# A change to a kernel

A Trainium2 kernel in Tile for eight cores. Each change is traced through the code before it is run; then its result is given, and at the end why.

## The inputs

From the reference program:

~~~python
D_MODEL = 1024
BATCH = 1
SEQ = 512
DEPTH = 2
CHUNK = 64
Q_BLOCK = 128
HEAD_DIM = 64
FOX_HEADS = 4
SB_HEADS = 4
SWA_HEADS = 8
SWA_KV_HEADS = 1
SWA_GROUP = SWA_HEADS // SWA_KV_HEADS
SWA_WINDOW = 128
WINDOW_CHUNKS = SWA_WINDOW // CHUNK
D_MIX = (FOX_HEADS + SB_HEADS + SWA_HEADS) * HEAD_DIM
FOX_W = FOX_HEADS * HEAD_DIM
SB_W = SB_HEADS * HEAD_DIM
SWA_W = SWA_HEADS * HEAD_DIM
SWA_KV_W = SWA_KV_HEADS * HEAD_DIM
IN_SPLITS = (FOX_W, FOX_W, FOX_W, FOX_HEADS, SB_W, SB_W, SB_W, SWA_W, SWA_KV_W, SWA_KV_W)
IN_COLS = sum(IN_SPLITS)
D_FF = 4 * D_MODEL
NUM_BUCKETS = 32
MAX_DISTANCE = 128
EPS = 1e-6
kernel_name = "hymba_style_fox_stickbreak_swa_sink_block"
_drawn_inputs = setup_float32
def setup_float32(seed: int = 0) -> dict:
    key = jax.random.key(0)
    ks = jax.random.split(key, 16)
    f32 = jnp.float32
    def gain(k, shape):
        return 1.0 + 0.02 * jax.random.normal(k, shape, f32)
    return {
        "x": jax.random.normal(ks[0], (BATCH, SEQ, D_MODEL), f32),
        "attn_norm_g": gain(ks[1], (DEPTH, D_MODEL)),
        "w_in": jax.random.normal(ks[2], (DEPTH, D_MODEL, IN_COLS), f32) * D_MODEL ** -0.5,
        "b_forget": jax.random.uniform(ks[3], (DEPTH, FOX_HEADS), f32, minval=1.0, maxval=4.0),
        "fox_q_norm_g": gain(ks[4], (DEPTH, HEAD_DIM)),
        "fox_k_norm_g": gain(ks[5], (DEPTH, HEAD_DIM)),
        "swa_q_norm_g": gain(ks[6], (DEPTH, HEAD_DIM)),
        "swa_k_norm_g": gain(ks[7], (DEPTH, HEAD_DIM)),
        "swa_sinks": 0.5 * jax.random.normal(ks[8], (DEPTH, SWA_HEADS), f32),
        "rel_bias": 0.5 * jax.random.normal(ks[9], (NUM_BUCKETS, SWA_HEADS), f32),
        "group_norm_g": gain(ks[10], (DEPTH, D_MIX)),
        "w_out": jax.random.normal(ks[11], (DEPTH, D_MIX, D_MODEL), f32) * D_MIX ** -0.5,
        "mlp_norm_g": gain(ks[12], (DEPTH, D_MODEL)),
        "w_up": jax.random.normal(ks[13], (DEPTH, D_MODEL, D_FF), f32) * D_MODEL ** -0.5,
        "w_down": jax.random.normal(ks[14], (DEPTH, D_FF, D_MODEL), f32) * D_FF ** -0.5,
    }
def setup_float32(seed=0):
    import zlib
    import numpy as np
    out = dict(_drawn_inputs(seed))
    spreads = {}
    factors = {'fox_q_norm_g': 8.0,
     'fox_k_norm_g': 7.959,
     'swa_q_norm_g': 5.359,
     'swa_k_norm_g': 5.168,
     'swa_sinks': 64.0,
     'group_norm_g': 3.053,
     'mlp_norm_g': 2.999}
    for name, (base, spread) in spreads.items():
        noise = np.random.default_rng([zlib.crc32(name.encode()), seed]).standard_normal(out[name].shape)
        drawn = base * np.exp(spread * noise) if base else spread * noise
        out[name] = jnp.asarray(drawn.astype(out[name].dtype))
    for name, factor in factors.items():
        out[name] = (out[name] * factor).astype(out[name].dtype)
    return out
def setup_inputs():
    return {k: jnp.asarray(v).astype(jnp.bfloat16) for k, v in setup_float32(0).items()}
~~~

## The kernel

This version passes the check below. Parts that the changes do not touch are left out, as marked.

~~~python
import math
import numpy as np
import ml_dtypes
import concourse.bass as bass
from concourse import mybir
AF = mybir.ActivationFunctionType
ALU = mybir.AluOpType
AX = mybir.AxisListType
BF = mybir.dt.bfloat16
HF = mybir.dt.float16
F32 = mybir.dt.float32
GROUPS = [list(range(8))]
NEG = -1e30
EPS = 1e-6
L = 2
def input_shard_spec():
    ax = ("core_a", "core_b", "hbm")
    return {"x": (None, ax, None), "w_up": (None, None, ax), "w_down": (None, ax, None)}
def _bucket(rel):
    half, max_exact = 16, 8
    side = np.where(rel > 0, half, 0)
    n = np.abs(rel)
    n_large = np.maximum(n, max_exact).astype(np.float32)
    large = max_exact + (
        np.log(n_large / np.float32(max_exact)).astype(np.float32)
        / np.float32(math.log(128 / max_exact))
        * np.float32(half - max_exact)
    ).astype(np.int32)
    large = np.minimum(large, half - 1)
    return side + np.where(n < max_exact, n, large)
# ... lines 31 to 62 left out
def kernel(tc, ins, outs):
# ... lines 64 to 71 left out
    tab_d = nc.dram_tensor("tab", [8, 192], BF, kind="Internal")
    def bc(ap, shape):
        return ap.to_broadcast(shape)
    with (
# ... lines 76 to 79 left out
    ):
        nc.scalar.preload_act_table_set("natural_log_exp_and_others")
        def ps(name, dt=F32):
            n = 512 if dt == F32 else 1024
            return pp.tile([128, n], dt, tag="b", name=name)
        def big8(name, shape):
            t = bigp.tile([128, 4096], HF, tag="big8", name=name)
            a = t[0:shape[0], :]
            if len(shape) == 3:
                return a.rearrange("p (a b) -> p a b", a=shape[1])
            return a.rearrange("p (a b c) -> p a b c", a=shape[1], b=shape[2])
        mm = nc.tensor.matmul
        act = nc.scalar.activation
        tt = nc.vector.tensor_tensor
        stt = nc.vector.scalar_tensor_tensor
        cb = sb.tile([128, big.shape[1]], BF, name="cb")
        cfm = sb.tile([128, 2], F32, name="cfm")
        oneh = sb.tile([32, 192], BF, name="oneh_s")
        xo = sb.tile([64, 1024], BF, name="xo")
        rel = sb.tile([32, 8], BF, name="rel")
        G = sb.tile([16, 128], BF, name="grow")
        G1 = sb.tile([32, 128], BF, name="grow1")
        G2 = sb.tile([4, 128], BF, name="grow2")
        sk = sb.tile([128, 2, 2], BF, name="sk")
        W = [sb.tile([128, 8, 385], BF, name=f"w_in{l}") for l in range(L)]
        WO = [sb.tile([128, 8, 1024], BF, name=f"w_o{l}") for l in range(L)]
        WU = [sb.tile([128, 8, 512], BF, name=f"w_u{l}") for l in range(L)]
        WD = [sb.tile([128, 4, 1024], BF, name=f"w_d{l}") for l in range(L)]
        base = pid * 64 + is_sb * 516
        hd4 = pid % 4
        def load_w_in(l):
            src = ins["w_in"][l]
            r = []
            for dst, off, n in (
                (0, base, 64), (64, pid * 64 + 1540, 64), (128, base + 256, 64),
                (192, 2052, 128), (320, base + 512, 64), (384, hd4 + 768, 1),
            ):
                sl = src[:, bass.ds(off, n)] if not isinstance(off, int) else src[:, off:off + n]
                r.append(nc.sync.dma_start(out=W[l][:, :, dst:dst + n], in_=sl.rearrange("(k p) c -> p k c", p=128)))
            return r
# ... lines 120 to 125 left out
        for i, nm in enumerate(("fox_q_norm_g", "fox_k_norm_g")):
            nc.sync.dma_start(out=G2[2 * i:2 + 2 * i, 0:64], in_=ins[nm][:, :])
        for i, nm in enumerate(("swa_q_norm_g", "swa_k_norm_g")):
# ... lines 129 to 137 left out
        def after(dmas, ins_):
            for d in dmas:
                tc.add_manual_dep(d.ins, ins_.ins.name, mybir.DependencyInfo(
                    mybir.DependencyClass.Sync, mybir.DependencyReason.DATA), reason="load order")
        def load_wo(l):
            return [nc.sync.dma_start(
                out=WO[l][64 * h:64 * h + 64, 4 * q:4 * q + 4, :],
                in_=ins["w_out"][l, 512 * h + 256 * q:512 * h + 256 * q + 256, :].rearrange("(r p) c -> p r c", p=64))
                for q in range(2) for h in range(2)]
        def load_mlp(l):
            r = []
            for q in range(2):
                r.append(nc.sync.dma_start(out=WU[l][:, 4 * q:4 * q + 4, :], in_=ins["w_up"][l, 512 * q:512 * q + 512, :].rearrange("(k p) f -> p k f", p=128)))
            for q in range(2):
                r.append(nc.sync.dma_start(out=WD[l][:, 2 * q:2 * q + 2, :], in_=ins["w_down"][l, 256 * q:256 * q + 256, :].rearrange("(k p) f -> p k f", p=128)))
            return r
        def cst(k):
            o, n = offs[k]
            return cb[:, o:o + n]
        anti, ones, cpre = cst("anti"), cst("ones"), cst("cpre")
        identity = sb.tile([128, 128], BF, name="identity")
        nc.gpsimd.memset(identity[:], 1.0)
        nc.gpsimd.affine_select(identity[:], identity[:], pattern=[[-1, 128]], compare_op=ALU.is_equal, fill=0.0, base=0, channel_multiplier=1)
        ident = identity[:]
        eps_t = sb.tile([128, 1], F32, name="eps_t")
        nc.vector.memset(eps_t[:], EPS)
        epsc = eps_t[:, 0:1]
        onef = sb.tile([1, 1], F32, name="onef")
        nc.vector.memset(onef[:], 1.0)
        def mean_sq(x, name):
            xsq = wk.tile([128, 8, 64], BF, name="xsq")
            act(xsq[:], x[:], AF.Square)
            pS = ps("pS")
            for c in range(8):
                mm(pS[:, 0:64], cst("mean"), xsq[:, c, :], start=(c == 0), stop=(c == 7), skip_group_check=True)
            mean_col(pS, xsq)
            return pS
        def mean_col(pS, xsq):
            for c in range(8):
                for h in range(2):
                    mm(pS[64 * h:64 * h + 64, 64:65], xsq[:, c, :], cst("mean")[:, 0:1], start=(c == 0), stop=(c == 7), skip_group_check=True)
        def row_scale(pS, name):
            ln = sb.tile([128, 64], F32, name="ln" + name)
            act(ln[:], pS[:, 0:64], AF.Ln, bias=epsc)
            al = sb.tile([128, 64], F32, name="al" + name)
            act(al[:], ln[:], AF.Exp, scale=-0.5)
            nc.vector.tensor_scalar(al[:], al[:], 1.0, None, ALU.min)
            return ln, al
        def row_col(pS, name):
            c = sb.tile([128, 1], F32, name="ac" + name)
            act(c[:], pS, AF.Ln, bias=epsc)
            act(c[:], c[:], AF.Exp, scale=-1.0)
            nc.vector.tensor_scalar(c[:], c[:], 1.0, None, ALU.min)
            return c
        def scaled_ms(pS, al2, name):
            so = sb.tile([128, 1], F32, name="so" + name)
            stt(so[:], pS, EPS, al2[:], ALU.add, ALU.mult)
            return so
        def send_rows(dst, x, c0, c1, gidx, al):
            for c in range(c0, c1):
                stt(dst[:, c, :], x[:, c, :], gcol[:, gidx + c:gidx + c + 1], al[:], ALU.mult, ALU.mult)
        xres = sb.tile([128, 8, 64], F32, name="xres")
        gcol = sb.tile([128, 48], F32, name="gcol")
        sqx = wk.tile([64, 1024], BF, name="sqx")
        ms0 = sb.tile([128, 1], F32, name="ms0")
        act(sqx[:], xo[:], AF.Square, scale=1.0 / 32, accum_out=ms0[0:64, :])
        act(ms0[64:128, :], ms0[0:64, :], AF.Copy)
        l0 = sb.tile([128, 1], F32, name="l0")
        act(l0[0:64, :], ms0[0:64, :], AF.Ln, bias=epsc[0:64, :])
        a0 = sb.tile([128, 1], F32, name="a0")
        act(a0[0:64, :], l0[0:64, :], AF.Exp, scale=-0.5)
        nc.vector.tensor_scalar(a0[0:64, :], a0[0:64, :], 1.0, None, ALU.min)
        xsc = sb.tile([64, 1024], HF, name="xsc")
# ... lines 211 to 218 left out
        sX = sb.tile([128, 8], F32, name="sX")
        xgX = sb.tile([128, 8, 64], HF, name="xgX")
# ... lines 221 to 231 left out
        pt = ps("pxo", BF)
# ... lines 233 to 236 left out
        dga = sb.tile([64, 64], F32, name="dga")
        nc.vector.tensor_scalar(dga[:], ident[0:64, 0:64], a0[0:64, 0:1], None, ALU.mult)
        onesf = sb.tile([64, 128], F32, name="onesf")
        nc.vector.memset(onesf[:], 1.0)
        mm(pa[:, 0:64], onesf[:], dga[:], start=True, stop=True)
        al = sb.tile([128, 64], F32, name="alx")
# ... lines 243 to 245 left out
        gA = sb.tile([128, 2], F32, name="gA")
        gB = sb.tile([128, 2], F32, name="gB")
        nc.vector.tensor_copy(gA[:], pg[:, 0:2])
        tt(gB[:], gA[:], pg[:, 2:4], ALU.mult)
        nc.vector.tensor_scalar(gA[:], gB[:], cfm[:, 0:1], cfm[:, 1:2], ALU.mult, ALU.add)
        nc.vector.tensor_scalar(gA[:], gA[:], 0.125, None, ALU.mult)
        skf = sb.tile([128, 2, 2], F32, name="skf")
        nc.vector.tensor_copy(skf[:], sk[:])
        RT = sb.tile([128, 4, 386], HF, name="RT")
        RW = RT[:, :, 0:384].rearrange("p j (g d) -> p j g d", g=6)
        VE = sb.tile([128, 4, 64], HF, name="VE")
        nc.gpsimd.memset(VE[:], 0.0)
        BR = sb.tile([128, 2, 128], BF, name="BR")
        pt = ps("ptab")
        mm(pt[0:8, 0:192], rel[:, :], oneh[:, :], start=True, stop=True)
        tab_s = sb.tile([8, 192], BF, name="tab_s")
        nc.vector.tensor_copy(tab_s[:], pt[0:8, 0:192])
        nc.sync.dma_start(out=tab_d[:, :], in_=tab_s[:])
        def toep_ap(start, np_, nf):
            a = tab_d[bass.ds(pid, 1), start:start + nf]
            return bass.AP(a.tensor, a.offset, [[1, np_], [1, nf]])
        nc.sync.dma_start(out=BR[0:64, 1, :], in_=toep_ap(0, 64, 128))
        nc.sync.dma_start(out=BR[64:128, 1, 0:64], in_=toep_ap(64, 64, 64))
# ... lines 269 to 271 left out
        late = load_wo(0) + load_mlp(0)
        pg = ps("pg3", BF)
        nc.tensor.transpose(pg[:, 0:32], G1[:, :], ident[0:32, 0:32])
        nc.vector.tensor_copy(gcol[:, 16:48], pg[:, 0:32])
        def warm(n):
            t = ps("warm")
            for _ in range(n):
                mm(t[:], cb[:, 0:128], cb[:, 0:512], start=True, stop=True, skip_group_check=True)
        def normed(l, pj, sgat, QT, KT, norm, gates, early):
            T = wk.tile([128, 4, 5], F32, name="T")
            sc = wk.tile([128, 4], F32, name="sc")
            rs = wk.tile([128, 4], F32, name="rs")
            for h in range(2):
                r = slice(64 * h, 64 * h + 64)
                nc.gpsimd.tensor_scalar(sc[r], sgat[r, h::2], EPS, None, ALU.mult)
                act(rs[r], sgat[r, h::2], AF.Ln)
            act(rs[:], rs[:], AF.Exp, scale=-0.5)
            sq = wk.tile([128, 4, 256], F32, name="sq")
            ng = len(norm)
            g0, gs = norm[0], norm[1] - norm[0]
            def squares(j):
                act(sq[:, j, :], pj[j][:, 0:256], AF.Square, scale=0.125)
                v = sq[:, j, :].rearrange("p (g d) -> p g d", g=4)
                nc.vector.tensor_reduce(T[:, j, g0::gs][:, 0:ng] if gs > 1 else T[:, j, 0:4], v[:, g0::gs] if gs > 1 else v, AX.X, ALU.add)
            def values(j):
                act(RT[:, j, 256:385], pj[j][:, 256:385], AF.Copy, scale=rs[:, j:j + 1])
            def scales(j0):
                t = T[:, j0:j0 + 2, 0:4]
                t = t if gs == 1 else t[:, :, g0::gs]
                tt(t, t, bc(sc[:, j0:j0 + 2].unsqueeze(2), [128, 2, ng]), ALU.add)
                act(t, t, AF.Ln)
                act(t, t, AF.Exp, scale=-0.5)
                if ng < 4:
                    nc.vector.tensor_copy(T[:, j0:j0 + 2, 0:4:2], bc(rs[:, j0:j0 + 2].unsqueeze(2), [128, 2, 2]))
            def turn(j):
                tt(RW[:, j, 0:4, :], pj[j][:, 0:256].rearrange("p (g d) -> p g d", g=4), bc(T[:, j, 0:4].unsqueeze(2), [128, 4, 64]), ALU.mult)
                pt = ps("pqk")
                for i in range(2):
                    mm(pt[:, 128 * i:128 * i + 128], RW[:, j, 2 * i:2 * i + 2, :], ident, start=True, stop=True, skip_group_check=True)
                r = slice(128 * j, 128 * j + 128)
                act(KT[:, r], pt[:, 128:256], AF.Copy)
                if j % 2:
                    act(QT[:, r], pt[:, 0:128], AF.Copy, scale=gA[:, l:l + 1])
                else:
                    nc.vector.tensor_scalar(QT[:, r], pt[:, 0:128], gA[:, l:l + 1], None, ALU.mult)
            warm(8)
            squares(0)
            values(0)
            squares(1)
            values(1)
            with tc.high_priority():
                scales(0)
            squares(2)
            squares(3)
            with tc.high_priority():
                scales(2)
            values(2)
            values(3)
            with tc.high_priority():
                gates()
            turn(0)
            turn(1)
            early()
            turn(2)
            turn(3)
            nc.gpsimd.tensor_copy(VE[0:64, :, :], RW[0:64, :, 4, :])
            nc.gpsimd.tensor_copy(VE[64:128, 1:4, :], RW[64:128, 0:3, 4, :])
        def swa_logits(QT, KT):
            zr = ps("zr")
            mm(zr[:, 0:128], anti, BR[:, 0, :], start=True, stop=False, skip_group_check=True)
            mm(zr[:, 128:512], anti, bc(BR[:, 1:2, :], [128, 3, 128]), start=False, stop=False, skip_group_check=True)
            for c in range(8):
                j, o = c // 2, c % 2
                q = QT[64:128, 64 * c:64 * c + 64]
                if o:
                    mm(zr[64:128, 128 * j:128 * j + 128], q, KT[64:128, 64 * c - 64:64 * c + 64], start=False, stop=True, skip_group_check=True)
                else:
                    mm(zr[0:64, 128 * j:128 * j + 64], q, KT[64:128, 64 * c:64 * c + 64], start=False, stop=True, skip_group_check=True)
                    if c:
                        mm(zr[0:64, 128 * j + 64:128 * j + 128], q, KT[64:128, 64 * c - 64:64 * c], start=False, stop=True, skip_group_check=True)
            return zr
        def swa_max(l, zr):
            mx = wk.tile([128, 4], F32, name="mx")
            nc.vector.tensor_reduce(mx[:], zr[:].rearrange("p (j k) -> p j k", j=4), AX.X, ALU.max)
            nm = wk.tile([128, 4], F32, name="nm")
            nc.vector.tensor_scalar(nm[:], mx[:], skf[:, 0, l:l + 1], -1.0, ALU.max, ALU.mult)
            return nm
        def swa_exp(l, zr, nm):
            es = wk.tile([128, 4], F32, name="es")
            act(es[:], nm[:], AF.Exp, bias=skf[:, 0, l:l + 1])
            P = wk.tile([128, 512], HF, name="Ps")
            sm = wk.tile([128, 4], F32, name="sms")
            for j in range(4):
                act(P[:, 128 * j:128 * j + 128], zr[:, 128 * j:128 * j + 128], AF.Exp, bias=nm[:, j:j + 1], accum_out=sm[:, j:j + 1])
            tt(sm[:], sm[:], es[:], ALU.add)
            nc.vector.reciprocal(sm[:], sm[:])
            return P, sm
        def swa_flip(P, rs):
            pt = ps("pts")
            for j in range(4):
                dg = wk.tile([128, 128], HF, name=f"dgs{j}")
                nc.vector.tensor_scalar(dg[:], ident, rs[:, j:j + 1], None, ALU.mult)
                mm(pt[:, 128 * j:128 * j + 128], P[:, 128 * j:128 * j + 128], dg[:], start=True, stop=True, skip_group_check=True)
            PT = wk.tile([128, 512], HF, name="PTs")
            act(PT[:, 0:256], pt[:, 0:256], AF.Copy)
            nc.vector.tensor_copy(PT[:, 256:512], pt[:, 256:512])
            return PT
        def swa_out(PT, po):
            for c in range(8):
                j = c // 2
                o = po[64:128, 64 * c:64 * c + 64]
                p = PT[:, 64 * c:64 * c + 64]
                mm(o, RW[:, j, 4, :] if c % 2 else VE[:, j, :], p, start=True, stop=True, skip_group_check=True)
        def send(po, msg):
            nc.vector.tensor_copy(msg[:, 256:512], po[:, 256:512])
            act(msg[:, 0:256], po[:, 0:256], AF.Copy)
        def fox(l, pj, sgat, QT, KT, msg):
            nch = wk.tile([128, 2, 4], BF, name="nch")
            def gates():
                f1 = wk.tile([128, 4], F32, name="f1")
                nc.vector.tensor_scalar(f1[:], RT[:, :, 384], skf[:, 1, l:l + 1], -1.0, ALU.add, ALU.mult)
                f2 = wk.tile([128, 4], F32, name="f2")
                nc.vector.tensor_scalar(f2[:], f1[:], 30.0, None, ALU.min)
                act(f2[:], f2[:], AF.Exp)
                act(f2[:], f2[:], AF.Ln, bias=1.0)
                nlf = wk.tile([128, 4], F32, name="nlf")
                tt(nlf[:], f1[:], f2[:], ALU.max)
                nh = wk.tile([128, 2, 4], BF, name="nh")
                nc.vector.tensor_copy(nh[:, 0, :], nlf[:])
                tt(nh[:, 1, :], nlf[:], nh[:, 0, :], ALU.subtract)
                pc = ps("pc")
                mm(pc[:, 0:4], cpre, nh[:, 0, :], start=True, stop=False, skip_group_check=True)
                mm(pc[:, 0:4], cpre, nh[:, 1, :], start=False, stop=False, skip_group_check=True)
                for i in range(3):
                    for h in range(2):
                        mm(pc[:, i + 1:4], ones, bc(nh[:, h, i:i + 1], [128, 3 - i]), start=False, stop=(i == 2 and h == 1), skip_group_check=True)
                nc.vector.tensor_copy(nch[:, 0, :], pc[:, 0:4])
                tt(nch[:, 1, :], pc[:, 0:4], nch[:, 0, :], ALU.subtract)
            nmf, smf = wk.tile([128, 4], F32, name="nmf"), wk.tile([128, 4], F32, name="smf")
            def logits(j):
                n = 128 * (j + 1)
                z = ps("zrow")
                mm(z[:, 128 * j:n], ident, cst("masku"), start=True, stop=False, skip_group_check=True)
                mm(z[:, 0:n], QT[0:64, 128 * j:n], KT[0:64, 0:n], start=False, stop=False, skip_group_check=True)
                for i in range(j + 1):
                    for h in range(2):
                        mm(z[:, 128 * i:128 * i + 128], bc(nch[:, h, i:i + 1], [128, 128]), ident, start=False, stop=(i == j and h == 1), skip_group_check=True)
                return z
            def top(j, z):
                nc.vector.tensor_reduce(nmf[:, j:j + 1], z[:, 0:128 * (j + 1)], AX.X, ALU.max, negate=True)
            def soft(j, z):
                n = 128 * (j + 1)
                P = wk.tile([128, 512], HF, name=f"Pf{j}")
                act(P[:, 0:n], z[:, 0:n], AF.Exp, bias=nmf[:, j:j + 1], accum_out=smf[:, j:j + 1])
                return P
            def diag(j):
                nc.vector.reciprocal(smf[:, j:j + 1], smf[:, j:j + 1])
                dg = wk.tile([128, 128], HF, name=f"dgf{j}")
                nc.vector.tensor_scalar(dg[:], ident, smf[:, j:j + 1], None, ALU.mult)
                return dg
            def flip(j, P, dg):
                n = 128 * (j + 1)
                pt = ps("ptf")
                for i in range(j + 1):
                    mm(pt[:, 128 * i:128 * i + 128], P[:, 128 * i:128 * i + 128], dg[:], start=True, stop=True, skip_group_check=True)
                PT = wk.tile([128, 512], HF, name=f"PT{j}")
                h = n // 2
                if j > 1:
                    act(PT[:, 0:h], pt[:, 0:h], AF.Copy)
                    nc.vector.tensor_copy(PT[:, h:n], pt[:, h:n])
                elif j:
                    nc.vector.tensor_copy(PT[:, 0:n], pt[:, 0:n])
                else:
                    act(PT[:, 0:n], pt[:, 0:n], AF.Copy)
                return PT
            def out_of(j, PT):
                for i in range(j + 1):
                    mm(po[0:64, 128 * j:128 * j + 128], RW[:, i, 5, :], PT[:, 128 * i:128 * i + 128], start=(i == 0), stop=(i == j), skip_group_check=True)
            zs = [None] * 4
            def early():
                zs[0] = logits(0)
                zs[1] = logits(1)
            normed(l, pj, sgat, QT, KT, (0, 1, 2, 3), gates, early)
            top(0, zs[0])
            top(1, zs[1])
            z3 = logits(3)
            zr = swa_logits(QT, KT)
            z2 = logits(2)
            P0 = soft(0, zs[0])
            P1 = soft(1, zs[1])
            d0 = diag(0)
            d1 = diag(1)
            f0 = flip(0, P0, d0)
            f1 = flip(1, P1, d1)
            top(3, z3)
            nm = swa_max(l, zr)
            P3 = soft(3, z3)
            top(2, z2)
            d3 = diag(3)
            f3 = flip(3, P3, d3)
            P2 = soft(2, z2)
            Ps, rs = swa_exp(l, zr, nm)
            d2 = diag(2)
            po = ps("po")
            out_of(0, f0)
            out_of(1, f1)
            f2 = flip(2, P2, d2)
            out_of(3, f3)
            fs = swa_flip(Ps, rs)
            out_of(2, f2)
            swa_out(fs, po)
            send(po, msg)
            warm(10)
        def stick(l, pj, sgat, QT, KT, msg):
            def logits(j):
                n = 128 * (j + 1)
                z = ps("zT")
                for i in range(j + 1):
                    mm(z[:, 128 * i:128 * i + 128], KT[0:64, 128 * i:128 * i + 128], QT[0:64, 128 * j:n], start=(i == 0), stop=False, skip_group_check=True)
                mm(z[:, 128 * j:n], ident, cst("masks"), start=False, stop=True, skip_group_check=True)
                return z
            def soft1(j, z):
                n = 128 * (j + 1)
                a = wk.tile([128, 512], F32, name=f"az{j % 2}")
                nc.vector.tensor_scalar(a[:, 0:n], z[:, 0:n], 30.0, None, ALU.min)
                act(a[:, 0:n], a[:, 0:n], AF.Exp)
                act(a[:, 0:n], a[:, 0:n], AF.Ln, bias=1.0)
                return a
            def soft2(j, z, a):
                n = 128 * (j + 1)
                lt = wk.tile([128, 512], HF, name=f"Pf{j}")
                stt(lt[:, 0:n], z[:, 0:n], 60000.0, a[:, 0:n], ALU.min, ALU.max)
                return lt
            def sums(j, z, ls):
                for i in range(j + 1):
                    lt = ls[:, 128 * i:128 * i + 128]
                    mm(z[:, 128 * i:128 * i + 128], cst("ntri"), lt, start=False, stop=(i == j), skip_group_check=True)
                    if i:
                        mm(z[:, 0:128 * i], cst("nones"), bc(lt.unsqueeze(1), [128, i, 128]), start=False, stop=(i == j), skip_group_check=True)
            def weights(j, z):
                n = 128 * (j + 1)
                p = wk.tile([128, 512], HF, name=f"PT{j}")
                act(p[:, 0:n], z[:, 0:n], AF.Exp)
                return p
            def out_of(j, p):
                for i in range(j + 1):
                    mm(po[0:64, 128 * j:128 * j + 128], RW[:, i, 5, :], p[:, 128 * i:128 * i + 128], start=(i == 0), stop=(i == j), skip_group_check=True)
            normed(l, pj, sgat, QT, KT, (1, 3), lambda: None, lambda: None)
            z3 = logits(3)
            z2 = logits(2)
            zr = swa_logits(QT, KT)
            z1 = logits(1)
            z0 = logits(0)
            a3 = soft1(3, z3)
            a2 = soft1(2, z2)
            nm = swa_max(l, zr)
            l3 = soft2(3, z3, a3)
            sums(3, z3, l3)
            l2 = soft2(2, z2, a2)
            Ps, rs = swa_exp(l, zr, nm)
            sums(2, z2, l2)
            w3 = weights(3, z3)
            a1 = soft1(1, z1)
            a0 = soft1(0, z0)
            fs = swa_flip(Ps, rs)
            po = ps("po")
            out_of(3, w3)
            w2 = weights(2, z2)
            l1 = soft2(1, z1, a1)
            l0 = soft2(0, z0, a0)
            sums(1, z1, l1)
            sums(0, z0, l0)
            swa_out(fs, po)
            out_of(2, w2)
            w1 = weights(1, z1)
            w0 = weights(0, z0)
            out_of(1, w1)
            out_of(0, w0)
            send(po, msg)
            warm(10)
        hT = hX.rearrange("p c r f -> p c (r f)")
        xcur = xres
        sgat = sX
        for l in range(L):
            pj = [ps(f"pj{j}") for j in range(4)]
            for ks in ((0, 1), (2, 3), (4, 5), (6, 7)):
                for j in range(4):
                    for k in ks:
                        mm(pj[j][:, 0:385], hT[:, k, 128 * j:128 * j + 128], W[l][:, k, :], start=(k == 0), stop=(k == 7))
            if l == 0:
                late += load_w_in(1)
            else:
                late = load_wo(1) + load_mlp(1)
                after(late, last_d)
            QT = sb.tile([128, 512], HF, name=f"QT{l}")
            KT = sb.tile([128, 512], HF, name=f"KT{l}")
            msg = sb.tile([128, 512], HF, name=f"msg{l}")
            with tc.If(pid < 4) as cmp:
                fox(l, pj, sgat, QT, KT, msg)
            with cmp.Else():
                stick(l, pj, sgat, QT, KT, msg)
            oR = sb.tile([128, 8, 64], HF, name=f"oR{l}")
            with tc.collective(replica_groups=GROUPS, shared_outs=[oR[:]], sems=1) as cc:
                inc = cc.remote_dma_broadcast_einops(
                    oR[:], msg[:].rearrange("p (s f) -> p s f", s=8), remote_sem=cc.sems[0], rearrange="R p S f -> S p R f")
                cc.wait_inc(cc.sems[0], inc, acquire=[oR[:]])
            sq = wk.tile([128, 8, 64], BF, name="sqo")
            tt(sq[:, 0:4], oR[:, 0:4], oR[:, 0:4], ALU.mult)
            act(sq[:, 4:8], oR[:, 4:8], AF.Square)
            og = wk.tile([128, 8, 64], HF, name="og")
            nc.gpsimd.tensor_tensor(og[:], oR[:], bc(gcol[:, 16 + 16 + 8 * l:16 + 24 + 8 * l].unsqueeze(2), [128, 8, 64]), ALU.mult)
            pgn = ps("pgn")
            for i in range(4):
                mm(pgn[:, 0:128], cst("mfull"), sq[:, i::4, :], start=(i == 0), stop=False, skip_group_check=True)
            for i in range(4):
                mm(pgn[:, 0:64], cst("mswa"), sq[:, 4 + i, :], start=False, stop=False, skip_group_check=True)
                mm(pgn[:, 64:128], cst("mswa"), sq[:, i, :], start=False, stop=(i == 3), skip_group_check=True)
            warm(5)
            Tl = wk.tile([128, 2, 64], F32, name="Tl")
            Tg = wk.tile([128, 2, 64], HF, name="Tg")
            act(Tl[:].rearrange("p a f -> p (a f)"), pgn[:, 0:128], AF.Ln, bias=epsc)
            act(Tg[:], Tl[:], AF.Exp, scale=-0.5)
            mix = wk.tile([128, 2, 4, 64], HF, name="mix")
            tt(mix[:], og[:].rearrange("p (a r) f -> p a r f", a=2), bc(Tg[:].unsqueeze(2), [128, 2, 4, 64]), ALU.mult)
            mixf = mix[:].rearrange("p a r f -> p (a r) f")
            xm = sb.tile([128, 8, 64], F32, name=f"xm{l}")
            xg = sb.tile([128, 8, 64], HF, name=f"xg{l}")
            hM = big8(f"hM{l}", [128, 8, 8, 64])
            with tc.collective(replica_groups=GROUPS, shared_outs=[hM], sems=4) as cc:
                for p in range(4):
                    px = ps("px")
                    for c in (2 * p, 2 * p + 1):
                        for R in range(8):
                            mm(px[:, 64 * (c % 2):64 * (c % 2) + 64], WO[l][:, R, 128 * c:128 * c + 128], mixf[:, R, :],
                               start=(R == 0), stop=(R == 7), skip_group_check=True)
                    s = slice(2 * p, 2 * p + 2)
                    tt(xm[:, s, :], px[:, 0:128].rearrange("p (c f) -> p c f", c=2), xcur[:, s, :], ALU.add)
# ... lines 609 to 613 left out
            r2 = sb.tile([128, 64], F32, name=f"r2{l}")
            act(r2[:], lnm[:], AF.Exp, scale=-1.0)
            a2 = sb.tile([128, 64], F32, name=f"a2{l}")
            stt(a2[:], al[:], 256.0, al[:], ALU.mult, ALU.mult)
            ia = sb.tile([128, 64], F32, name=f"ia{l}")
# ... lines 619 to 626 left out
            U = []
            for f in range(4):
                u = wk.tile([128, 512], HF, name=f"u{f}")
# ... lines 630 to 632 left out
            D = big8(f"D{l}", [128, 8, 8, 64])
            DR = big8(f"DR{l}", [128, 8, 8, 64])
            xn = sb.tile([128, 8, 64], F32, name=f"xn{l}")
            last = l == L - 1
            if not last:
                hN = big8(f"hN{l}", [128, 8, 8, 64])
                sG = sb.tile([128, 8], F32, name=f"sG{l}")
                xgn = sb.tile([128, 8, 64], HF, name=f"xgn{l}")
                shared = [DR, hN, sG[:]]
                nsem = 9
            else:
                yT = sb.tile([128, 8, 64], BF, name="yT")
                yrow = sb.tile([64, 4, 256], BF, name="yrow")
                yp = [bigp.tile([128, 4096], BF, tag="big8", name=f"yall{p}")[0:64, :].rearrange("p (a b c) -> p a b c", a=2, b=8) for p in range(2)]
# ... lines 647 to 649 left out
            xs = wk.tile([128, 8, 64], BF, name="xs")
            with tc.collective(replica_groups=GROUPS, shared_outs=shared, sems=nsem) as cc:
# ... lines 652 to 664 left out
                def total(p):
# ... lines 666 to 669 left out
                    t = wk.tile([128, 2, 64], F32, name="t")
# ... lines 671 to 679 left out
                        py = ps("py", BF)
# ... lines 681 to 713 left out
~~~

## The check

Each version is built for the chip and then run in the instruction-level simulator with its race detector on. The run must end, and the outputs must be finite and agree with the reference within bounds. A version can fail by a data race, a semaphore race, a deadlock, NaN or inf, wrong values, a read of memory that it has not written, or a refusal by the build. The simulator fills memory that was never written with NaN and refuses most reads of bytes that still belong to an earlier tile. Tile gives a tile its slot at its first write; tiles of one tag take their slots in the order in which the code first writes them, while other ready work may be reordered; a deadlock over slots is found when the kernel is built.

## Change 1, to the kernel above

~~~diff
--- before.py
+++ after.py
@@ -277,7 +277,7 @@
             t = ps("warm")
             for _ in range(n):
                 mm(t[:], cb[:, 0:128], cb[:, 0:512], start=True, stop=True, skip_group_check=True)
-        def normed(l, pj, sgat, QT, KT, norm, gates, early):
+        def normed(l, pj, sgat, QT, KT, norm, gate):
             T = wk.tile([128, 4, 5], F32, name="T")
             sc = wk.tile([128, 4], F32, name="sc")
             rs = wk.tile([128, 4], F32, name="rs")
@@ -295,51 +295,74 @@
                 nc.vector.tensor_reduce(T[:, j, g0::gs][:, 0:ng] if gs > 1 else T[:, j, 0:4], v[:, g0::gs] if gs > 1 else v, AX.X, ALU.add)
             def values(j):
                 act(RT[:, j, 256:385], pj[j][:, 256:385], AF.Copy, scale=rs[:, j:j + 1])
-            def scales(j0):
+            def scale_arg(j0):
                 t = T[:, j0:j0 + 2, 0:4]
                 t = t if gs == 1 else t[:, :, g0::gs]
                 tt(t, t, bc(sc[:, j0:j0 + 2].unsqueeze(2), [128, 2, ng]), ALU.add)
-                act(t, t, AF.Ln)
-                act(t, t, AF.Exp, scale=-0.5)
                 if ng < 4:
                     nc.vector.tensor_copy(T[:, j0:j0 + 2, 0:4:2], bc(rs[:, j0:j0 + 2].unsqueeze(2), [128, 2, 2]))
+                return t
+            def apply(j):
+                tt(RW[:, j, 0:4, :], pj[j][:, 0:256].rearrange("p (g d) -> p g d", g=4), bc(T[:, j, 0:4].unsqueeze(2), [128, 4, 64]), ALU.mult)
             def turn(j):
-                tt(RW[:, j, 0:4, :], pj[j][:, 0:256].rearrange("p (g d) -> p g d", g=4), bc(T[:, j, 0:4].unsqueeze(2), [128, 4, 64]), ALU.mult)
                 pt = ps("pqk")
                 for i in range(2):
                     mm(pt[:, 128 * i:128 * i + 128], RW[:, j, 2 * i:2 * i + 2, :], ident, start=True, stop=True, skip_group_check=True)
-                r = slice(128 * j, 128 * j + 128)
-                act(KT[:, r], pt[:, 128:256], AF.Copy)
+                return pt
+            def key(j, pt):
+                act(KT[:, 128 * j:128 * j + 128], pt[:, 128:256], AF.Copy)
+            def query(j, pt):
                 if j % 2:
-                    act(QT[:, r], pt[:, 0:128], AF.Copy, scale=gA[:, l:l + 1])
+                    act(QT[:, 128 * j:128 * j + 128], pt[:, 0:128], AF.Copy, scale=gA[:, l:l + 1])
                 else:
-                    nc.vector.tensor_scalar(QT[:, r], pt[:, 0:128], gA[:, l:l + 1], None, ALU.mult)
-            warm(8)
+                    nc.vector.tensor_scalar(QT[:, 128 * j:128 * j + 128], pt[:, 0:128], gA[:, l:l + 1], None, ALU.mult)
+            warm(6)
             squares(0)
+            squares(1)
             values(0)
-            squares(1)
-            values(1)
-            with tc.high_priority():
-                scales(0)
+            t0 = scale_arg(0)
             squares(2)
             squares(3)
-            with tc.high_priority():
-                scales(2)
+            act(t0, t0, AF.Ln)
+            values(1)
+            act(t0, t0, AF.Exp, scale=-0.5)
+            t2 = scale_arg(2)
             values(2)
+            apply(0)
+            q0 = turn(0)
+            act(t2, t2, AF.Ln)
             values(3)
-            with tc.high_priority():
-                gates()
-            turn(0)
-            turn(1)
-            early()
-            turn(2)
-            turn(3)
+            act(t2, t2, AF.Exp, scale=-0.5)
+            apply(1)
+            q1 = turn(1)
+            zr = swa_bias()
+            warm(1)
+            gate[0]()
+            apply(2)
+            q2 = turn(2)
+            gate[1]()
+            key(0, q0)
+            gate[2]()
+            query(0, q0)
+            key(1, q1)
+            apply(3)
+            q3 = turn(3)
+            query(1, q1)
+            gate[3]()
+            query(2, q2)
+            key(2, q2)
+            key(3, q3)
+            query(3, q3)
+            gate[4]()
             nc.gpsimd.tensor_copy(VE[0:64, :, :], RW[0:64, :, 4, :])
             nc.gpsimd.tensor_copy(VE[64:128, 1:4, :], RW[64:128, 0:3, 4, :])
-        def swa_logits(QT, KT):
+            return zr
+        def swa_bias():
             zr = ps("zr")
             mm(zr[:, 0:128], anti, BR[:, 0, :], start=True, stop=False, skip_group_check=True)
             mm(zr[:, 128:512], anti, bc(BR[:, 1:2, :], [128, 3, 128]), start=False, stop=False, skip_group_check=True)
+            return zr
+        def swa_logits(zr, QT, KT):
             for c in range(8):
                 j, o = c // 2, c % 2
                 q = QT[64:128, 64 * c:64 * c + 64]
@@ -349,7 +372,6 @@
                     mm(zr[0:64, 128 * j:128 * j + 64], q, KT[64:128, 64 * c:64 * c + 64], start=False, stop=True, skip_group_check=True)
                     if c:
                         mm(zr[0:64, 128 * j + 64:128 * j + 128], q, KT[64:128, 64 * c - 64:64 * c], start=False, stop=True, skip_group_check=True)
-            return zr
         def swa_max(l, zr):
             mx = wk.tile([128, 4], F32, name="mx")
             nc.vector.tensor_reduce(mx[:], zr[:].rearrange("p (j k) -> p j k", j=4), AX.X, ALU.max)
@@ -363,42 +385,52 @@
             sm = wk.tile([128, 4], F32, name="sms")
             for j in range(4):
                 act(P[:, 128 * j:128 * j + 128], zr[:, 128 * j:128 * j + 128], AF.Exp, bias=nm[:, j:j + 1], accum_out=sm[:, j:j + 1])
+            return P, sm, es
+        def swa_diag(sm, es):
             tt(sm[:], sm[:], es[:], ALU.add)
             nc.vector.reciprocal(sm[:], sm[:])
-            return P, sm
-        def swa_flip(P, rs):
+            r = []
+            for j in range(4):
+                dg = wk.tile([128, 128], HF, name=f"dgs{j}")
+                nc.vector.tensor_scalar(dg[:], ident, sm[:, j:j + 1], None, ALU.mult)
+                r.append(dg)
+            return r
+        def swa_flip(P, dgs):
             pt = ps("pts")
             for j in range(4):
-                dg = wk.tile([128, 128], HF, name=f"dgs{j}")
-                nc.vector.tensor_scalar(dg[:], ident, rs[:, j:j + 1], None, ALU.mult)
-                mm(pt[:, 128 * j:128 * j + 128], P[:, 128 * j:128 * j + 128], dg[:], start=True, stop=True, skip_group_check=True)
+                mm(pt[:, 128 * j:128 * j + 128], P[:, 128 * j:128 * j + 128], dgs[j][:], start=True, stop=True, skip_group_check=True)
             PT = wk.tile([128, 512], HF, name="PTs")
-            act(PT[:, 0:256], pt[:, 0:256], AF.Copy)
-            nc.vector.tensor_copy(PT[:, 256:512], pt[:, 256:512])
-            return PT
+            return pt, PT
+        def half(PT, pt, n, which):
+            h = n // 2
+            if which == 0:
+                act(PT[:, 0:h], pt[:, 0:h], AF.Copy)
+            else:
+                nc.vector.tensor_copy(PT[:, h:n], pt[:, h:n])
         def swa_out(PT, po):
             for c in range(8):
                 j = c // 2
                 o = po[64:128, 64 * c:64 * c + 64]
                 p = PT[:, 64 * c:64 * c + 64]
                 mm(o, RW[:, j, 4, :] if c % 2 else VE[:, j, :], p, start=True, stop=True, skip_group_check=True)
-        def send(po, msg):
-            nc.vector.tensor_copy(msg[:, 256:512], po[:, 256:512])
-            act(msg[:, 0:256], po[:, 0:256], AF.Copy)
         def fox(l, pj, sgat, QT, KT, msg):
             nch = wk.tile([128, 2, 4], BF, name="nch")
-            def gates():
-                f1 = wk.tile([128, 4], F32, name="f1")
+            f1 = wk.tile([128, 4], F32, name="f1")
+            f2 = wk.tile([128, 4], F32, name="f2")
+            nlf = wk.tile([128, 4], F32, name="nlf")
+            nh = wk.tile([128, 2, 4], BF, name="nh")
+            def gate0():
                 nc.vector.tensor_scalar(f1[:], RT[:, :, 384], skf[:, 1, l:l + 1], -1.0, ALU.add, ALU.mult)
-                f2 = wk.tile([128, 4], F32, name="f2")
                 nc.vector.tensor_scalar(f2[:], f1[:], 30.0, None, ALU.min)
+            def gate1():
                 act(f2[:], f2[:], AF.Exp)
+            def gate2():
                 act(f2[:], f2[:], AF.Ln, bias=1.0)
-                nlf = wk.tile([128, 4], F32, name="nlf")
+            def gate3():
                 tt(nlf[:], f1[:], f2[:], ALU.max)
-                nh = wk.tile([128, 2, 4], BF, name="nh")
                 nc.vector.tensor_copy(nh[:, 0, :], nlf[:])
                 tt(nh[:, 1, :], nlf[:], nh[:, 0, :], ALU.subtract)
+            def gate4():
                 pc = ps("pc")
                 mm(pc[:, 0:4], cpre, nh[:, 0, :], start=True, stop=False, skip_group_check=True)
                 mm(pc[:, 0:4], cpre, nh[:, 1, :], start=False, stop=False, skip_group_check=True)
@@ -408,10 +440,11 @@
                 nc.vector.tensor_copy(nch[:, 0, :], pc[:, 0:4])
                 tt(nch[:, 1, :], pc[:, 0:4], nch[:, 0, :], ALU.subtract)
             nmf, smf = wk.tile([128, 4], F32, name="nmf"), wk.tile([128, 4], F32, name="smf")
+            z01 = []
             def logits(j):
                 n = 128 * (j + 1)
-                z = ps("zrow")
-                mm(z[:, 128 * j:n], ident, cst("masku"), start=True, stop=False, skip_group_check=True)
+                z = ps("zrow") if j else z01[0][:, 256:384]
+                mm(z[:, 128 * j:n], ident, cst("masku"), start=bool(j), stop=False, skip_group_check=True)
                 mm(z[:, 0:n], QT[0:64, 128 * j:n], KT[0:64, 0:n], start=False, stop=False, skip_group_check=True)
                 for i in range(j + 1):
                     for h in range(2):
@@ -430,73 +463,76 @@
                 nc.vector.tensor_scalar(dg[:], ident, smf[:, j:j + 1], None, ALU.mult)
                 return dg
             def flip(j, P, dg):
-                n = 128 * (j + 1)
                 pt = ps("ptf")
                 for i in range(j + 1):
                     mm(pt[:, 128 * i:128 * i + 128], P[:, 128 * i:128 * i + 128], dg[:], start=True, stop=True, skip_group_check=True)
-                PT = wk.tile([128, 512], HF, name=f"PT{j}")
-                h = n // 2
-                if j > 1:
-                    act(PT[:, 0:h], pt[:, 0:h], AF.Copy)
-                    nc.vector.tensor_copy(PT[:, h:n], pt[:, h:n])
-                elif j:
-                    nc.vector.tensor_copy(PT[:, 0:n], pt[:, 0:n])
-                else:
-                    act(PT[:, 0:n], pt[:, 0:n], AF.Copy)
-                return PT
+                return pt, wk.tile([128, 512], HF, name=f"PT{j}")
             def out_of(j, PT):
                 for i in range(j + 1):
                     mm(po[0:64, 128 * j:128 * j + 128], RW[:, i, 5, :], PT[:, 128 * i:128 * i + 128], start=(i == 0), stop=(i == j), skip_group_check=True)
-            zs = [None] * 4
-            def early():
-                zs[0] = logits(0)
-                zs[1] = logits(1)
-            normed(l, pj, sgat, QT, KT, (0, 1, 2, 3), gates, early)
-            top(0, zs[0])
-            top(1, zs[1])
+            zr = normed(l, pj, sgat, QT, KT, (0, 1, 2, 3), (gate0, gate1, gate2, gate3, gate4))
+            swa_logits(zr, QT, KT)
             z3 = logits(3)
-            zr = swa_logits(QT, KT)
+            nm = swa_max(l, zr)
             z2 = logits(2)
-            P0 = soft(0, zs[0])
-            P1 = soft(1, zs[1])
-            d0 = diag(0)
-            d1 = diag(1)
-            f0 = flip(0, P0, d0)
-            f1 = flip(1, P1, d1)
+            z1 = logits(1)
+            z01.append(z1)
+            z0 = logits(0)
+            warm(3)
             top(3, z3)
-            nm = swa_max(l, zr)
+            Ps, sm, es = swa_exp(l, zr, nm)
+            top(2, z2)
+            top(1, z1)
+            top(0, z0)
             P3 = soft(3, z3)
-            top(2, z2)
+            dgs = swa_diag(sm, es)
+            ptS, PTS = swa_flip(Ps, dgs)
+            P2 = soft(2, z2)
             d3 = diag(3)
-            f3 = flip(3, P3, d3)
-            P2 = soft(2, z2)
-            Ps, rs = swa_exp(l, zr, nm)
+            pt3, PT3 = flip(3, P3, d3)
+            half(PTS, ptS, 512, 0)
+            half(PTS, ptS, 512, 1)
+            P1 = soft(1, z1)
             d2 = diag(2)
             po = ps("po")
-            out_of(0, f0)
-            out_of(1, f1)
-            f2 = flip(2, P2, d2)
-            out_of(3, f3)
-            fs = swa_flip(Ps, rs)
-            out_of(2, f2)
-            swa_out(fs, po)
-            send(po, msg)
-            warm(10)
+            swa_out(PTS, po)
+            pt2, PT2 = flip(2, P2, d2)
+            half(PT3, pt3, 512, 0)
+            half(PT3, pt3, 512, 1)
+            P0 = soft(0, z0)
+            d1 = diag(1)
+            pt1, PT1 = flip(1, P1, d1)
+            out_of(3, PT3)
+            half(PT2, pt2, 384, 0)
+            half(PT2, pt2, 384, 1)
+            d0 = diag(0)
+            pt0, PT0 = flip(0, P0, d0)
+            out_of(2, PT2)
+            nc.vector.tensor_copy(PT1[:, 0:256], pt1[:, 0:256])
+            act(PT0[:, 0:128], pt0[:, 0:128], AF.Copy)
+            nc.vector.tensor_copy(msg[:, 256:512], po[:, 256:512])
+            out_of(1, PT1)
+            out_of(0, PT0)
+            act(msg[:, 0:256], po[:, 0:256], AF.Copy)
+            warm(8)
         def stick(l, pj, sgat, QT, KT, msg):
+            z01 = []
             def logits(j):
                 n = 128 * (j + 1)
-                z = ps("zT")
+                z = ps("zT") if j else z01[0][:, 256:384]
                 for i in range(j + 1):
-                    mm(z[:, 128 * i:128 * i + 128], KT[0:64, 128 * i:128 * i + 128], QT[0:64, 128 * j:n], start=(i == 0), stop=False, skip_group_check=True)
+                    mm(z[:, 128 * i:128 * i + 128], KT[0:64, 128 * i:128 * i + 128], QT[0:64, 128 * j:n], start=(i == 0 and j > 0), stop=False, skip_group_check=True)
                 mm(z[:, 128 * j:n], ident, cst("masks"), start=False, stop=True, skip_group_check=True)
                 return z
-            def soft1(j, z):
+            def clip(j, z):
                 n = 128 * (j + 1)
-                a = wk.tile([128, 512], F32, name=f"az{j % 2}")
+                a = wk.tile([128, n], F32, name=f"az{j}")
                 nc.vector.tensor_scalar(a[:, 0:n], z[:, 0:n], 30.0, None, ALU.min)
-                act(a[:, 0:n], a[:, 0:n], AF.Exp)
-                act(a[:, 0:n], a[:, 0:n], AF.Ln, bias=1.0)
                 return a
+            def e(j, a):
+                act(a[:, 0:128 * (j + 1)], a[:, 0:128 * (j + 1)], AF.Exp)
+            def ln1(j, a):
+                act(a[:, 0:128 * (j + 1)], a[:, 0:128 * (j + 1)], AF.Ln, bias=1.0)
             def soft2(j, z, a):
                 n = 128 * (j + 1)
                 lt = wk.tile([128, 512], HF, name=f"Pf{j}")
@@ -516,39 +552,52 @@
             def out_of(j, p):
                 for i in range(j + 1):
                     mm(po[0:64, 128 * j:128 * j + 128], RW[:, i, 5, :], p[:, 128 * i:128 * i + 128], start=(i == 0), stop=(i == j), skip_group_check=True)
-            normed(l, pj, sgat, QT, KT, (1, 3), lambda: None, lambda: None)
+            zr = normed(l, pj, sgat, QT, KT, (1, 3), [lambda: None] * 5)
             z3 = logits(3)
             z2 = logits(2)
-            zr = swa_logits(QT, KT)
+            swa_logits(zr, QT, KT)
             z1 = logits(1)
+            z01.append(z1)
             z0 = logits(0)
-            a3 = soft1(3, z3)
-            a2 = soft1(2, z2)
+            a3 = clip(3, z3)
+            a2 = clip(2, z2)
+            e(3, a3)
             nm = swa_max(l, zr)
+            e(2, a2)
+            ln1(3, a3)
+            ln1(2, a2)
             l3 = soft2(3, z3, a3)
+            a1 = clip(1, z1)
+            a0 = clip(0, z0)
             sums(3, z3, l3)
             l2 = soft2(2, z2, a2)
-            Ps, rs = swa_exp(l, zr, nm)
+            e(1, a1)
             sums(2, z2, l2)
-            w3 = weights(3, z3)
-            a1 = soft1(1, z1)
-            a0 = soft1(0, z0)
-            fs = swa_flip(Ps, rs)
-            po = ps("po")
-            out_of(3, w3)
-            w2 = weights(2, z2)
+            e(0, a0)
+            ln1(1, a1)
+            ln1(0, a0)
+            Ps, sm, es = swa_exp(l, zr, nm)
             l1 = soft2(1, z1, a1)
             l0 = soft2(0, z0, a0)
             sums(1, z1, l1)
             sums(0, z0, l0)
-            swa_out(fs, po)
-            out_of(2, w2)
+            w3 = weights(3, z3)
+            dgs = swa_diag(sm, es)
+            ptS, PTS = swa_flip(Ps, dgs)
+            w2 = weights(2, z2)
+            po = ps("po")
+            out_of(3, w3)
+            half(PTS, ptS, 512, 0)
+            half(PTS, ptS, 512, 1)
             w1 = weights(1, z1)
             w0 = weights(0, z0)
+            swa_out(PTS, po)
+            out_of(2, w2)
+            nc.vector.tensor_copy(msg[:, 256:512], po[:, 256:512])
             out_of(1, w1)
             out_of(0, w0)
-            send(po, msg)
-            warm(10)
+            act(msg[:, 0:256], po[:, 0:256], AF.Copy)
+            warm(8)
         hT = hX.rearrange("p c r f -> p c (r f)")
         xcur = xres
         sgat = sX
@@ -566,10 +615,13 @@
             QT = sb.tile([128, 512], HF, name=f"QT{l}")
             KT = sb.tile([128, 512], HF, name=f"KT{l}")
             msg = sb.tile([128, 512], HF, name=f"msg{l}")
+            ordered = {mybir.EngineType.PE, mybir.EngineType.DVE, mybir.EngineType.Activation}
             with tc.If(pid < 4) as cmp:
-                fox(l, pj, sgat, QT, KT, msg)
+                with tc.manual_schedule(engines=ordered):
+                    fox(l, pj, sgat, QT, KT, msg)
             with cmp.Else():
-                stick(l, pj, sgat, QT, KT, msg)
+                with tc.manual_schedule(engines=ordered):
+                    stick(l, pj, sgat, QT, KT, msg)
             oR = sb.tile([128, 8, 64], HF, name=f"oR{l}")
             with tc.collective(replica_groups=GROUPS, shared_outs=[oR[:]], sems=1) as cc:
                 inc = cc.remote_dma_broadcast_einops(
~~~

### Trace

1. Hunks, in order.
 - `normed`: takes a five-entry `gate`, splits `scales`/`turn` into `scale_arg`, `apply`, `turn`, `key`, `query`, drops three `tc.high_priority()` blocks, and calls `swa_bias` and `warm(1)` midway. Touches T, RT, QT, KT and tag "b" banks.
 - `swa_logits`: its two bias matmuls move to `swa_bias`; `zr` is passed in.
 - `swa_exp`/`swa_flip`: split into `swa_diag`, `swa_flip`, `half`; `send` disappears.
 - `fox`: gates cut in five; z0 moves to columns 256:384 of z1's bank; the whole tail is reordered.
 - `stick`: the same z0 move; `soft1` becomes `clip`, `e`, `ln1`; tags az0 to az3 replace az0 and az1; reordered.
 - Layer loop: both branches run under `tc.manual_schedule` for PE, DVE and Activation.

2. Does every T column exist before use? In fox, `squares(0)` and `squares(1)` precede `scale_arg(0)`; `squares(2)` and `squares(3)` precede `scale_arg(2)`. Ln and Exp of `t0` precede `apply(0)` and `apply(1)`; Ln and Exp of `t2` precede `apply(2)` and `apply(3)`. In stick, `norm` is (1, 3), so g0=1, gs=2, and `t` covers columns 1 and 3. The copy of `rs` into `T[:, j0:j0 + 2, 0:4:2]` now comes before Ln/Exp, but it fills columns 0 and 2 only. The move changes no value.

3. Are QT, KT and the gates complete? `key` and `query` are each called for 0, 1, 2, 3, after `turn` of the same j, which follows `apply(j)`. `gate[0]` reads `RT[:, :, 384]`, and all four `values` calls come first. f2 is clipped, exponentiated in gate1, logged in gate2, and read in gate3; gate4 writes `nch`. All this precedes the first `logits`. f1, f2, nlf and nh are created earlier in Python, but each has its own name and is first written in its gate. Closed.

4. z0 inside z1's bank: does `start=False` add onto stale data? Fox `logits(1)` first issues `mm(z[:, 128:256], ..., start=True)`. The Trainium skill's page on PSUM says that such a matmul clears the bits over the whole 2 KiB bank for the quadrants written; M is 128 here, so all four. Columns 0:128 and 256:384 therefore start clear. The later QK matmul overwrites 0:128 and adds on 128:256. For z0, `masku` with `start=bool(0)` meets clear bits at 256:384 and overwrites; QK and the two `nch` matmuls add. `z01.append(z1)` runs between the two calls, and `warm(3)` follows in another tile.

5. The same question in stick. `logits(1)` has i=0 with start true on 0:128; i=1 overwrites 128:256; the mask adds. For j=0, `start=(i == 0 and j > 0)` is false, so QK overwrites clear bits at 256:384 and the mask adds. `sums(1, z1, l1)` touches only 0:256 and `sums(0, z0, l0)` only 256:384, neither with start, so neither clears the other. Bounds: `z[:, 0:128]` of a 128-wide slice fits.

6. Does sharing make an unordered bank access? DVE reads z1 in `soft2(1)` and z0 in `soft2(0)`; PE writes `sums(1)` and `sums(0)` afterwards; ACT reads in `weights(1)` and `weights(0)`. z0 is a slice of the same tile, so Tile sees one tensor and serializes two engines on its bank. `manual_schedule` is told engines, and nothing printed removes dependency tracking.

7. Can early `zr` bias lose its bits? Its bank is cleared by the first bias matmul, and 128:512 is overwritten by the second. `zr` stays live until `swa_exp`, and other tiles use other banks. `swa_logits` then adds with start false. BR was loaded before the layer loop.

8. Slots under fixed order: could PE block on a bank whose reader sits behind it? Walk fox in program order.
 - pj0..pj3 plus `warm(6)`: 5 banks.
 - q0: apply(0) has ended pj0, leaving pj1, pj2, pj3, q0: 4.
 - q1, then zr: pj2, pj3, q0, q1, zr: 5; `warm(1)`: 6.
 - q2: pj3, q0, q1, zr, q2: 5. q3: after `query(0)`, `key(1)` and `apply(3)`, q1, q2, zr, q3: 4.
 - pc and zr: 2. Then zr, z3, z2, z1: 4, and `warm(3)`: 5.
 - ptS with z2, z1: 3; pt3 with z1, ptS: 3; po makes 3 or 4; pt2 with z1, pt3, po: 4; pt1 and pt0 with po: at most 4.
 The peak is 6 of eight banks. Stick has zr, z3, z2, z1, then z2, z1, ptS, po: no more. Every release depends on instructions earlier in program order, so one order serves all three ordered queues. The pool's own count is left out, but the old version already needed pj0..pj3 and warm.

9. Does the fox tail read anything too early? `top(3)`, `top(2)`, `top(1)`, `top(0)` each precede their `soft`. P3 precedes `diag(3)`, P2 `diag(2)`, P1 `diag(1)`, P0 `diag(0)`. Each flip has its P and dg. `half` for PT3 covers 0:256 and 256:512; for PT2 h is 192, so 0:192 and 192:384. PT1 gets 256 columns and PT0 128. All are filled before `out_of`.

10. The split `msg` copy: is po[:, 256:512] finished? Rows 0:64 come from `out_of(3)` and `out_of(2)`, rows 64:128 from `swa_out`; all three precede the DVE copy in both branches. `out_of(1)` and `out_of(0)` then write columns 0:256 with start, which clears bits but not data, and on quadrants 0 and 1 only, while no unfinished accumulation remains there. The ACT copy of 0:256 comes last. PE writing the bank DVE reads is a same-tile pair, which Tile serializes.

11. Stick's remaining order: clip, e, ln1 run in turn for each j before `soft2(j)`; `sums(j)` precede `weights(j)`; `weights` precede `out_of`. VE is filled by GpSimd at the end of `normed`, outside the ordered set; `swa_out` reads it and the tile dependency holds. GpSimd's operands there are SBUF.

12. Space: az grows from 2 x 2048 = 4096 to 512+1024+1536+2048 = 5120 bytes per partition per buffer. The total cannot be formed from the printed lines; growth is small.

13. Weighing: no fault was followed to the end. The riskiest new access is z0's write without start in z1's bank, closed by z1's first matmul with `start=True`, issued earlier on PE. What remains is how the builder treats `manual_schedule` inside an If, which no printed line contradicts. The forecast is a pass.

Verdict before the run: it passes the check (chance of passing: 82 in 100).

### Result

The version passed the check.

## Why change 1 passed

A near version deadlocked:

~~~text
concourse.bass_interp.DeadlockException: Deadlock detected!
Tile zT_654 (needed by I-655, InstMatmult from kernel.py::521) is waiting for a slot of tag 'b' of pool 'ps' (bufs=8); all of that tag's slots are held by pj0_265, pj1_266, pj2_267, pj3_268, zT_628, zT_634, zT_650, zr_605.
If the tiles on a line above must be live at the same time, raise bufs= for their tag or give some of them another tag.
Core 0, ins I-656, InstMatmult from kernel.py::522 deadlocked waiting for instruction I-655, InstMatmult from kernel.py::521 to start in instruction I-656
[cut]
~~~

From that version to this one:

~~~diff
--- before.py
+++ after.py
@@ -441,8 +441,9 @@
                 tt(nch[:, 1, :], pc[:, 0:4], nch[:, 0, :], ALU.subtract)
             nmf, smf = wk.tile([128, 4], F32, name="nmf"), wk.tile([128, 4], F32, name="smf")
+            z01 = []
             def logits(j):
                 n = 128 * (j + 1)
-                z = ps("zrow")
-                mm(z[:, 128 * j:n], ident, cst("masku"), start=True, stop=False, skip_group_check=True)
+                z = ps("zrow") if j else z01[0][:, 256:384]
+                mm(z[:, 128 * j:n], ident, cst("masku"), start=bool(j), stop=False, skip_group_check=True)
                 mm(z[:, 0:n], QT[0:64, 128 * j:n], KT[0:64, 0:n], start=False, stop=False, skip_group_check=True)
                 for i in range(j + 1):
@@ -476,4 +477,5 @@
             z2 = logits(2)
             z1 = logits(1)
+            z01.append(z1)
             z0 = logits(0)
             warm(3)
@@ -515,14 +517,15 @@
             warm(8)
         def stick(l, pj, sgat, QT, KT, msg):
+            z01 = []
             def logits(j):
                 n = 128 * (j + 1)
-                z = ps("zT")
+                z = ps("zT") if j else z01[0][:, 256:384]
                 for i in range(j + 1):
-                    mm(z[:, 128 * i:128 * i + 128], KT[0:64, 128 * i:128 * i + 128], QT[0:64, 128 * j:n], start=(i == 0), stop=False, skip_group_check=True)
+                    mm(z[:, 128 * i:128 * i + 128], KT[0:64, 128 * i:128 * i + 128], QT[0:64, 128 * j:n], start=(i == 0 and j > 0), stop=False, skip_group_check=True)
                 mm(z[:, 128 * j:n], ident, cst("masks"), start=False, stop=True, skip_group_check=True)
                 return z
             def clip(j, z):
                 n = 128 * (j + 1)
-                a = wk.tile([128, 512], F32, name=f"az{j % 2}")
+                a = wk.tile([128, n], F32, name=f"az{j}")
                 nc.vector.tensor_scalar(a[:, 0:n], z[:, 0:n], 30.0, None, ALU.min)
                 return a
@@ -555,6 +558,6 @@
             swa_logits(zr, QT, KT)
             z1 = logits(1)
+            z01.append(z1)
             z0 = logits(0)
-            warm(3)
             a3 = clip(3, z3)
             a2 = clip(2, z2)
~~~

The easiest break was slots of tag "b", and `z = ps("zT") if j else z01[0][:, 256:384]` prevents it. The message gives the rule: `bufs=8`, and pj0 to pj3 still hold four slots while the logits run. They are allocated before `tc.If` and read in both arms, so release likely waits for the join. An arm therefore has four slots.

In `stick`, zr, z3, z2 and z1 fill them. The near version gave z0 its own tile: zT_654 waits while zT_628, zT_634, zT_650, zr_605 and the four pj are held. Under fixed order the cycle is likely this: zr ends at `swa_exp`, behind `e(0, a0)` on Activation, which needs `clip(0, z0)`; z3, z2 and z1 need `sums`, behind z0 on PE. Now z0 takes no slot.

The sharing is sound because z1's first matmul has `start=True`; the PSUM page says this clears the bank's bits over the written quadrants, so z0's start-free matmul overwrites.

In `fox`, `warm(3)` still asks for a ninth slot, but zr ends at `swa_exp`, which needs nothing from PE behind `warm(3)`. It only waits. Dropping `warm(3)` from `stick` seems not to decide the case (not run). The tags `az{j}` differ too: under `az{j % 2}`, `clip(0, z0)` takes the tag of a2 before `soft2(2, z2, a2)` has read it, which one buffer could not allow. The buffer count of `wk` is not printed, and the message names only tag "b".

On a chip. No chip run of this version is shown, and a pass in the simulator leaves that open.

The trace in hindsight. The forecast was right, but the slot reason was wrong. Steps 4 and 5 closed the value risk of the shared bank.

Step 8 is false: "apply(0) has ended pj0, leaving pj1, pj2, pj3, q0: 4" is 5, since the message, from the `stick` arm, shows all pj held later still, and `fox` reads them through the same `normed`. Every later count in that walk, the `stick` line included, leaves out held pj in the same way. q2 and q3 each bring 8, not 5 and 4; "pc and zr: 2" is 6; zr, z3, z2, z1 make 8, not 4. "The peak is 6 of eight banks" is 8, with `warm(3)` waiting for a ninth. "Every release depends on instructions earlier in program order" fails there: `swa_exp`, which frees zr, comes after `warm(3)`.

Step 7's BR claim rested partly on left-out lines. The pass settles the doubts over space and `manual_schedule` inside the If.

To carry over. When arms of an If get a fixed engine order, count slots with tiles allocated before the If and read in both arms as held throughout. For each tile beyond the count, check that some holder's last reader does not depend on work queued behind it.
